# Two-layer modulated block stack: state-space scan, latent attention, pooling, MLP

A Trainium2 kernel in raw Bass, and a series of changes to it. Each change is traced through the code, then its result is given.

The kernel is written per engine, with every cross-engine order made by explicit semaphores. The SP streams weight panels through the two slots of `w_raw` and modulation rows through the two slots of `mod_rows`; the ACT and DVE split each panel into `w_hi` and `w_lo`, and the PE multiplies into the PSUM tensors `g[0]`, `g[1]`, `m01` and `pair`. In each layer a `mixer` walks slots, each taking at most one attention unit (head and chunk) and at most one slice of the state-space scan, the group norm or the pooling product. `block_product` computes most of the modulation values on the DVE in step with the panels, and `mod_step` tells the SP when a row slot may be reloaded.

## The inputs

The reference program's inputs, by name, type and shape:

~~~text
x: float32 [1, 512, 1024]
c: float32 [1, 1024]
ctx: float32 [1, 256, 1024]
c_ctx: float32 [1024]
mod_w: float32 [2, 1024, 6144]
mod_b: float32 [2, 6144]
norm1_w: float32 [2, 1024]
norm2_w: float32 [2, 1024]
w_in: float32 [2, 1024, 2092]
conv_w: float32 [2, 4, 896]
conv_b: float32 [2, 896]
dt_bias: float32 [2, 2, 6]
a_log: float32 [2, 2, 6]
ssd_d: float32 [2, 6]
ssd_norm_w: float32 [2, 384]
q_a_norm_w: float32 [2, 256]
w_q_b: float32 [2, 256, 576]
kv_a_norm_w: float32 [2, 256]
w_kv_b: float32 [2, 256, 768]
pool_w: float32 [2, 4, 64, 64]
pool_scale: float32 [2, 256]
w_out: float32 [2, 1024, 1024]
w_mlp1: float32 [2, 1024, 4096]
w_mlp2: float32 [2, 4096, 1024]
final_norm_w: float32 [1024]
~~~

## The kernel

This version passes the check below. Parts that the changes do not touch are left out, as marked.

~~~python
from contextlib import ExitStack
import concourse.bass as bass
from concourse import mybir
F32 = mybir.dt.float32
F32R = mybir.dt.float32r
BF16 = mybir.dt.bfloat16
ALU = mybir.AluOpType
ACT = mybir.ActivationFunctionType
AX = mybir.AxisListType
P = 128
D_MODEL, SEQ, CTX_LEN, DEPTH = 1024, 512, 256, 2
T = SEQ + CTX_LEN
KB = D_MODEL // P
EPS = 1e-6
HEADS, HD, GROUPS, STATE = 6, 64, 2, 128
INNER = HEADS * HD
GH = HEADS // GROUPS
GW = GH * HD
QK_NOPE, QK_ROPE, V_HEAD = 64, 32, 64
QK_DIM = QK_NOPE + QK_ROPE
LORA = 256
D_FF = 4 * D_MODEL
NCH = T // P
XCH = SEQ // P
GAP = 8
XO = GAP
CO = GAP + SEQ + GAP
ROW = CO + CTX_LEN + GAP
SPAN = CO + CTX_LEN - XO
B_MISC, B_KVA, B_XS, B_B, B_C, B_QA, B_Z, B_POOL = 0, 1, 3, 6, 8, 10, 12, 15
NBLK = 17
CTX_BLOCKS = B_C
B_ATT = B_KVA
IN_PANELS, OUT_PANELS, FF_GROUPS = NBLK, KB, 4
LAYER_PANELS = IN_PANELS + OUT_PANELS + FF_GROUPS * 2 * KB
MOD_PANELS = 6 * KB
SH1, SC1, G1, SH2, SC2, G2 = range(6)
MOD_EARLY = KB
MOD_START = KB
MOD_IN = 2 * KB
MOD_OUT = 2 * KB
MOD_PER_GROUP = MOD_PANELS // FF_GROUPS
FIRST_IN = MOD_START
FIRST_OUT = FIRST_IN + MOD_IN
FIRST_MLP = FIRST_OUT + MOD_OUT
PV = {}
_at = 0
for _name, _n in (("mod_b", 48), ("norm1", 8), ("norm2", 8), ("conv_w", 28), ("conv_b", 7), ("ssd_norm", 3),
                  ("qa_norm", 2), ("kva_norm", 2), ("pool_scale", 2), ("dt_bias", 12), ("a_log", 12), ("ssd_d", 6)):
    PV[_name] = (_at, _at + _n)
    _at += _n
NPV = _at
CV = {}
# ... lines 54 to 58 left out
NCV = _at
def part_columns(part):
    return ((0, SEQ), (XO, XO + SEQ)) if part == 0 else ((SEQ, T), (CO, CO + CTX_LEN))
def chunk_at(c):
    return XO + P * c if c < XCH else CO + P * (c - XCH)
def build(nc, panels, mod_early, mod_late, x_in, cond_in, cond_rows, params, final_w, consts, masks, wqb_in, wkvb_in, poolw_in, out):
    ctx = ExitStack()
    with ctx:
# ... lines 67 to 125 left out
        DTN = NCH * 2 * HEADS
# ... lines 127 to 129 left out
        g = [ctx.enter_context(nc.psum_tensor(f"g{i}", [P, 1024], F32)) for i in range(2)]
        m01 = ctx.enter_context(nc.psum_tensor("m01", [P, 1024], F32))
        pair = ctx.enter_context(nc.psum_tensor("pair", [P, 1024], F32))
        pd, pmod = pair[:, 0:512], pair[:, 512:1024]
        def sem(name):
            return ctx.enter_context(nc.semaphore(name))
# ... lines 136 to 150 left out
        both_layers = {n: sem(n) for n in added}
        def before(L, name):
            return L * added[name]
        names = ("gaps_zero", "conv_done", "tok_ready",
# ... lines 155 to 161 left out
        S = [{**both_layers, **{n: sem(f"{n}_{L}") for n in names}} for L in range(DEPTH)]
        block = ctx.enter_context(nc.Block())
        def c_(name, rows=slice(0, P)):
            return cst[rows, CV[name][0]:CV[name][1]]
        def p_(L, name, i=0, n=1):
            return par[:, L, PV[name][0] + i:PV[name][0] + i + n]
        ident, ones = c_("ident"), c_("ones")
        parts = (0, 1)
        def out_parts(L):
            return (0, 1) if L < DEPTH - 1 else (0,)
        def out_tokens(L):
            return T if L < DEPTH - 1 else SEQ
        def block_parts(L, blk):
            return (0, 1) if L < DEPTH - 1 or blk < CTX_BLOCKS else (0,)
        def span(L, blk):
            return SPAN if len(block_parts(L, blk)) > 1 else SEQ
        def ctx_seen(L, blk):
            return 1 + L * IN_PANELS + min(blk + 1, IN_PANELS if L < DEPTH - 1 else CTX_BLOCKS)
        RUN_OUT, RUN_MLP = [1, 2 + FF_GROUPS], [2, 3 + FF_GROUPS]
        NORM_RUN = [0, RUN_OUT[0], RUN_MLP[0] + FF_GROUPS - 1, RUN_OUT[1], RUN_MLP[1] + FF_GROUPS - 1]
        NORMS = 2 * DEPTH + 1
        first_panel = [L * LAYER_PANELS for L in range(DEPTH)]
        LAST_PANEL = DEPTH * LAYER_PANELS - 1
        CODES = ((B_KVA, "kva_norm"), (B_QA, "qa_norm"))
        MIX = (B_Z, B_Z + 1, B_Z + 2, B_ATT, B_ATT + 1, B_ATT + 2, B_POOL, B_POOL + 1)
        MIX_ORDER = (0, 1, 2, 6, 7, 3, 4, 5)
        def hb(c):
            return proj[:, B_XS:B_XS + 3, :].rearrange("p b w -> p (b w)")[:, c * INNER:(c + 1) * INNER]
        BACK = (5, 4, 3, 2, 1)
        FORW = (4, 5, 0, 1, 2, 3)
        def wanted(L):
            return [c for c in FORW if c < XCH or L < DEPTH - 1]
        def units(L):
            return [(h, c) for h in range(HEADS) for c in range(out_tokens(L) // P)]
        def slices(L):
            out = [("back", j, c) for j, c in enumerate(BACK)]
            seen = 0
            for j, c in enumerate(FORW):
                if c in wanted(L):
                    out += [("tiles0", j, c, seen), ("tiles1", j, c, seen), ("sum", j, c, seen), ("gate", j, c, seen)]
                    seen += 1
                else:
                    out.append(("state", j, c))
            return out + [("norm0",), ("norm1",), ("norm2",), ("pool0",), ("pool1",)]
        def slots(L):
            return range(max(len(units(L)) + 1, len(slices(L))))
        def kchunks(c):
            return range(NCH) if c < XCH else range(XCH, NCH)
        def prepares(L, t):
            us = units(L)
            if t < len(us) and us[t][0] + 1 < HEADS and us[t][1] < 2:
                return us[t][0] + 1, us[t][1]
            return None, None
        DTI = {n: i for i, ns in enumerate((("v",), ("mag",), ("e",), ("den",), ("s",), ("s2", "csn"), ("poly", "w"), ("dt",),
                                            ("adt",), ("ecs",))) for n in ns}
        def dv(name):
            return dts[:, DTI[name], :]
        def by_chunk(name):
            return dv(name).rearrange("p (c d h) -> p c d h", c=NCH, d=2)
        def by_dir(name):
            return dv(name).rearrange("p (d c h) -> p d c h", d=2, c=NCH)
        @block.sync
        def _(sp):
            def raw_dma(n, i=0, stride=0):
                sp.wait_ge(lo_ready, n - 1 + stride * i)
                sp.dma_start(w_raw[:, n % 2], panels[bass.ds(n + stride * i, 1)].rearrange("a p k n -> p (a k) n"))\
                  .then_inc(raw_loaded[n % 2], 16)
            def block_dma(q, i=0, stride=0):
                if q > 1:
                    sp.wait_ge(mod_step, q - 1 + stride * i)
                sp.dma_start(mod_rows[:, q % 2], mod_late[bass.ds(q + stride * i, 1)].rearrange("a p k -> p (a k)"))\
                  .then_inc(mod_loaded[q % 2], 16)
            def cond_dma():
                sp.dma_start(cond_b[:], cond_rows).then_inc(cond_loaded, 16)
            def early_dma(b):
                a, z = b * MOD_EARLY // 2, (b + 1) * MOD_EARLY // 2
                sp.dma_start(mod_raw[:, a:z], mod_early[a:z].rearrange("a p k n -> p a k n")).then_inc(early_loaded[b], 16)
            sp.dma_start(cond[:], cond_in).then_inc(cond_loaded, 16)
            cond_dma()
            block_dma(0)
            block_dma(1)
            sp.dma_start(cst[:], consts).then_inc(const_loaded, 16)
            sp.dma_start(msk[:], masks).then_inc(const_loaded, 16)
            sp.dma_start(par[:], params).then_inc(const_loaded, 16)
            sp.dma_start(fin_w[:], final_w).then_inc(const_loaded, 16)
            early_dma(0)
            block_dma(2)
            block_dma(3)
            sp.dma_start(xres[:], x_in).then_inc(x_loaded, 16)
            block_dma(4)
            block_dma(5)
            early_dma(1)
            for q in range(6, MOD_START):
                block_dma(q)
            for n in range(2):
                sp.dma_start(w_raw[:, n], panels[n]).then_inc(raw_loaded[n], 16)
            for n in range(2):
                raw_dma(2 + n)
                block_dma(FIRST_IN + n)
            with sp.Fori(0, MOD_IN // 2 - 1) as i:
                for n in range(2):
                    raw_dma(4 + n, i, 2)
                    block_dma(FIRST_IN + 2 + n, i, 2)
            raw_dma(IN_PANELS + 1)
            sp.wait_ge(S[0]["pool_sum"], 2)
            sp.wait_ge(S[0]["gated"], len(wanted(0)))
            cond_dma()
            with sp.Fori(0, OUT_PANELS // 2) as i:
                for n in range(2):
                    raw_dma(IN_PANELS + 2 + n, i, 2)
                    block_dma(FIRST_OUT + 2 * n, i, 4)
                    block_dma(FIRST_OUT + 2 * n + 1, i, 4)
            with sp.Fori(0, FF_GROUPS) as i:
                for j in range(2 * KB):
# ... lines 276 to 284 left out
            for k in range(0, KB, 2):
                sp.wait_ge(norm_hi, 2 * DEPTH * KB + k + 2)
                sp.dma_start(out[:, k:k + 2], xres[:, k:k + 2, 0:SEQ]).then_inc(out_stored, 16)
            sp.wait_ge(out_stored, 16 * KB // 2)
        @block.gpsimd
        def _(pool):
            chain = [0]
            def link(ins):
                chain[0] += 1
                ins.then_inc(pool_chain, 1)
                pool.wait_ge(pool_chain, chain[0])
# ... lines 296 to 301 left out
            def pooling(L, b):
# ... lines 303 to 306 left out
                pool.wait_ge(s["gaps_zero"], 3)
                pool.wait_ge(psum_free, 1 + first_panel[L] + IN_PANELS)
                pool.wait_ge(ctx_free, ctx_seen(L, blk))
                pool.wait_ge(mod_step, (FIRST_OUT if L == 0 else FIRST_MLP + MOD_PANELS))
                u = proj[:, blk, :]
                link(nc.gpsimd.tensor_tensor(pool_a[:, 1:end], u[:, 0:end - 1], u[:, 1:end], ALU.add))
# ... lines 313 to 327 left out
            def norm_ctx(v):
                a, z = SEQ, T
                pool.wait_ge(rstd_ready, v + 1)
                def scale(k):
                    if k >= 2:
                        pool.wait_ge(ctx_lo, KB * v + k - 1)
                    nc.gpsimd.tensor_tensor(tmp[:, k % 2, a:z], xres[:, k, a:z], rstd[:, a:z], ALU.mult).then_inc(ctx_scaled, 1)
                scale(0)
                for k in range(KB):
# ... lines 337 to 341 left out
            def query_weights(L):
                pool.wait_ge(panel_used, 1 + first_panel[L] + IN_PANELS)
                pool.dma_start(wqb[:], wqb_in[L]).then_inc(S[L]["q_loaded"], 16)
            def other_weights(L):
                if L:
                    pool.wait_ge(S[L - 1]["k_ready"], HEADS)
                    pool.wait_ge(S[L - 1]["v_ready"], before(L - 1, "v_ready") + NCH)
                    pool.wait_ge(S[L - 1]["pool_mm"], 2)
                pool.dma_start(wkvb[:], wkvb_in[L]).then_inc(S[L]["kv_loaded"], 16)
                pool.dma_start(poolw[:], poolw_in[L]).then_inc(S[L]["poolw_loaded"], 16)
            def ropes(L):
                s = S[L]
                R = slice(QK_NOPE, QK_DIM)
# ... lines 355 to 374 left out
        def _(act):
            A = nc.scalar.activation
            chain = [0]
            def link(ins):
                chain[0] += 1
                ins.then_inc(act_chain, 1)
                act.wait_ge(act_chain, chain[0])
            def hi_part(n, i=0, stride=0):
                act.wait_ge(raw_loaded[n % 2], 16 * (n // 2 + 1) + 8 * stride * i)
                if n > 1 or stride:
                    act.wait_ge(panel_used, 1 + n - 1 + stride * i)
                A(w_hi[:, n % 2], w_raw[:, n % 2], ACT.Copy).then_inc(hi_ready, 1)
            def square(run, m, W, n=None, i=0, stride=0):
                if n is not None:
                    act.wait_ge(psum_free, 1 + n + 1 + stride * i)
                if m >= 3:
                    act.wait_ge(sq_added, (KB - 1) * run + m - 2 + (KB - 1) * i)
                A(rstd[:, 0:W] if m == 0 else sq[:, m % 2, 0:W], xres[:, m, 0:W], ACT.Square).then_inc(sq_ready, 1)
            def norm_rstd(v, W):
                act.wait_ge(sum_ready, v + 1)
                link(A(rstd[:, 0:W], m01[:, 0:W], ACT.Ln, bias=eps[:], scale=1.0 / D_MODEL))
                A(rstd[:, 0:W], rstd[:, 0:W], ACT.Exp, scale=-0.5).then_inc(rstd_ready, 1)
# ... lines 397 to 409 left out
            def evacuate_in(n, blk, i=0, stride=0):
                act.wait_ge(panel_used, 1 + n + 1 + stride * i)
                A(proj[:, bass.ds(blk + stride * i, 1), XO:XO + SEQ] if stride else proj[:, blk, XO:XO + SEQ],
                  g[n % 2][:, 0:SEQ], ACT.Copy).then_inc(psum_free, 1)
# ... lines 414 to 423 left out
            def conv_last(L, b):
                s = S[L]
                act.wait_ge(s["conv_acc"], before(L, "conv_acc") + b + 1)
                to = XO + span(L, B_XS + b)
                A(proj[:, B_XS + b, XO:to], wide[:, b % 2, XO:to], ACT.Silu).then_inc(s["conv_done"], 1)
# ... lines 429 to 440 left out
            def code_rstd(L, j):
# ... lines 442 to 445 left out
                W = T if len(block_parts(L, CODES[j][0])) > 1 else SEQ
# ... lines 447 to 449 left out
            def copy_tok(L, c):
                act.wait_ge(S[L]["tok_tp"], before(L, "tok_tp") + c + 1)
                A(tok[:, c, :], m01[:, 0:5 * P], ACT.Copy).then_inc(S[L]["tok_ready"], 1)
            def gate_values(L, b):
                act.wait_ge(psum_free, 1 + first_panel[L] + B_Z + b + 1)
                act.wait_ge(ctx_free, ctx_seen(L, B_Z + b))
                to = XO + span(L, B_Z + b)
                A(proj[:, B_Z + b, XO:to], proj[:, B_Z + b, XO:to], ACT.Silu).then_inc(S[L]["z_done"], 1)
# ... lines 458 to 475 left out
            def mixer(L):
# ... lines 477 to 490 left out
                def copy_value(c):
                    act.wait_ge(s["v_ready"], before(L, "v_ready") + c + 1)
                    A(vtok[:, c, :], g[c % 2][:, 0:INNER], ACT.Copy).then_inc(s["v_done"], 1)
# ... lines 494 to 512 left out
                def prepare(h, stage):
                    if stage == 0:
                        act.wait_ge(s["q_ready"], h + 1)
                        if h >= 2:
                            act.wait_ge(s["s_ready"], nq * (h - 1))
                        A(qT[0:QK_DIM, h % 2, 0:n_out], g[1][0:QK_DIM, 0:n_out], ACT.Copy).then_inc(s["q_copied"], 1)
                        copy_swapped(h + 1, g[1][QK_DIM:P, 0:SEQ])
                    else:
                        act.wait_ge(s["k_ready"], h + 1)
                        A(kT[0:QK_NOPE, h % 2, 0:T], g[1][0:QK_NOPE, 0:T], ACT.Copy).then_inc(s["k_copied"], 1)
# ... lines 523 to 539 left out
                def group_rstd(srcs, n):
# ... lines 541 to 544 left out
                    link(ins)
                    A(rstd[:, 0:n_out], rstd[:, 0:n_out], ACT.Exp, scale=-0.5).then_inc(s["grstd_ready"], 1)
                def square(slot, b):
                    to = XO + span(L, B_Z + b)
                    return A(wide[:, slot, XO:to], proj[:, B_Z + b, XO:to], ACT.Square)
# ... lines 550 to 574 left out
                for t in slots(L):
# ... lines 576 to 580 left out
                    if t < len(us):
# ... lines 582 to 585 left out
                        A(Pm[:, t % 2, lo:T], g[0][:, lo:T], ACT.Exp, bias=sm[:, t % 2, 0:1], scale=float(QK_DIM) ** -0.5,
                          accum_out=sm[:, t % 2, 1:2]).then_inc(s["p_ready"], 1)
                    if t < len(sl):
                        slice_work(*sl[t])
# ... lines 590 to 592 left out
                def mix_hi(k):
                    for part in out_parts(L):
                        (a, z), (pa, pz) = part_columns(part)
                        ins = A(act_hi[:, k, a:z], proj[:, MIX[k], pa:pz], ACT.Copy)
                    ins.then_inc(s["mix_hi"], 1)
                if L == 0:
                    act.wait_ge(cond_loaded, 48)
                    A(cond_b[:], cond_b[:], ACT.Silu).then_inc(cond_ready, 1)
                act.wait_ge(s["pv_ready"], len(us))
                act.wait_ge(s["ssd_done"], 3)
# ... lines 603 to 635 left out
                else:
                    with act.Fori(0, FF_GROUPS - 1) as i:
                        group(i, 0, False)
                    group(0, S2 * (FF_GROUPS - 1), True)
            act.wait_ge(cond_loaded, 32)
            A(cond[:], cond[:], ACT.Silu).then_inc(cond_ready, 1)
            A(cond_b[:], cond_b[:], ACT.Silu).then_inc(cond_ready, 1)
            nc.scalar.preload_act_table_set("natural_log_exp_and_others")
            act.wait_ge(x_loaded, 16)
            act.wait_ge(cond_ready, 3)
            for m in range(KB):
                square(0, m, T)
            hi_part(0)
            hi_part(1)
            for L in range(DEPTH):
                first = first_panel[L]
                norm_rstd(2 * L, T)
                norm_apply(2 * L, L, 1)
                with act.Fori(0, CTX_BLOCKS // 4) as i:
# ... lines 655 to 672 left out
        def _(dve):
            TT, TS, STT = nc.vector.tensor_tensor, nc.vector.tensor_scalar, nc.vector.scalar_tensor_tensor
            chain = [0]
            def link(ins):
                chain[0] += 1
                ins.then_inc(dve_chain, 1)
                dve.wait_ge(dve_chain, chain[0])
            def lo_part(n, i=0, stride=0):
                dve.wait_ge(hi_ready, n + 1 + stride * i)
                TT(w_lo[:, n % 2], w_raw[:, n % 2], w_hi[:, n % 2].bitcast(F32), ALU.subtract).then_inc(lo_ready, 1)
            def modulation(L, seg0, seg1, used):
                dve.wait_ge(mod_step, used)
                dve.wait_ge(const_loaded, 64)
                for seg in range(seg0, seg1):
# ... lines 687 to 693 left out
            def make_gain(L, which):
                seg = (SC1 if which == 1 else SC2) * KB
                w = p_(L, "norm1" if which == 1 else "norm2", 0, KB).rearrange("p (m c) -> p m c", c=1).broadcast_to([P, KB, 2])
                link(STT(out=gain[:], in0=modv[:, L, seg:seg + KB, :], scalar=1.0, in1=w, op0=ALU.add, op1=ALU.mult))
            def add_square(run, m, W, i=0):
# ... lines 699 to 701 left out
                if m >= 2:
                    dve.wait_ge(sq_added, (KB - 1) * run + m - 1 + (KB - 1) * i)
                TT(rstd[:, 0:W], rstd[:, 0:W], sq[:, m % 2, 0:W], ALU.add).then_inc(sq_added, 1)
            def norm(v, L, which):
                shift = (SH1 if which == 1 else SH2) * KB
# ... lines 707 to 713 left out
                for k in range(KB):
# ... lines 715 to 717 left out
                    STT(out=act_lo[:, k, 0:SEQ], in0=tmp[:, k % 2, 0:SEQ], scalar=modv[:, L, shift + k, 0:1],
                        in1=act_hi[:, k, 0:SEQ].bitcast(F32), op0=ALU.add, op1=ALU.subtract).then_inc(norm_lo, 1)
            def evacuate_in(n, blk, L, i=0, stride=0):
                dve.wait_ge(panel_used, 1 + n + 1 + stride * i)
                nc.vector.tensor_copy(
                    proj[:, bass.ds(blk + stride * i, 1), CO:CO + CTX_LEN] if stride else proj[:, blk, CO:CO + CTX_LEN],
                    g[n % 2][:, SEQ:T]).then_inc(ctx_free, 1)
            def conv_taps(L, b):
                s = S[L]
                dve.wait_ge(s["conv_pre"], before(L, "conv_pre") + b + 1)
                n = span(L, B_XS + b)
                w = wide[:, b % 2, XO:XO + n]
# ... lines 730 to 735 left out
            def small(L):
                s = S[L]
                dve.wait_ge(s["dt_tp"], before(L, "dt_tp") + 1)
                link(TT(by_chunk("v").rearrange("p c d h -> p c (d h)"), pd[:, 0:DTN].rearrange("p (c j) -> p c j", c=NCH),
                        p_(L, "dt_bias", 0, 12).rearrange("p (c j) -> p c j", c=1).broadcast_to([P, NCH, 12]), ALU.add))
                dve.sem_inc(s["dt_pre"], 1)
                dve.wait_ge(s["dt_exp"], before(L, "dt_exp") + 2)
                link(TS(dv("den"), dv("e"), 2.0, None, ALU.add))
                link(nc.vector.reciprocal(dv("den"), dv("den")))
# ... lines 745 to 752 left out
                STT(out=dv("adt").rearrange("p (c j) -> p c j", c=NCH), in0=dv("dt").rearrange("p (c j) -> p c j", c=NCH),
                    scalar=-1.0, in1=a_exp[:, L, :].rearrange("p (c j) -> p c j", c=1).broadcast_to([P, NCH, 12]),
                    op0=ALU.mult, op1=ALU.mult).then_inc(s["adt_ready"], 1)
                dve.wait_ge(s["cs_ready"], before(L, "cs_ready") + 1)
                link(TS(dv("csn"), pd[:, 128:200], -1.0, None, ALU.mult))
                for d in range(2):
                    ins = TT(by_dir("w")[:, d], pd[:, 200:272].rearrange("p (c d h) -> p d c h", c=NCH, d=2)[:, d],
                             by_dir("csn")[:, d], ALU.add)
                ins.then_inc(s["cs_neg"], 1)
                dve.wait_ge(s["cs_exp"], before(L, "cs_exp") + 3)
                for d in range(2):
                    link(TT(by_dir("w")[:, d], by_dir("e")[:, d], by_chunk("dt").rearrange("p c d h -> p d c h")[:, d], ALU.mult))
            def per_head(ap):
                return ap.rearrange("p (h j) -> p h j", j=1).broadcast_to([P, HEADS, HD])
            def by_head(ap):
                return ap.rearrange("p (h j) -> p h j", j=HD)
# ... lines 769 to 777 left out
            def code_norm(L, j):
# ... lines 779 to 781 left out
                for b in range(2):
                    for part in block_parts(L, b0):
                        (a, z), (pa, pz) = part_columns(part)
                        ins = STT(out=proj[:, b0 + b, pa:pz], in0=proj[:, b0 + b, pa:pz], scalar=p_(L, w, b),
                                  in1=rstd[:, a:z], op0=ALU.mult, op1=ALU.mult)
                ins.then_inc(s["code_ready"], 1)
            def mixer(L):
                s = S[L]
# ... lines 790 to 795 left out
                def tiles(c, seen, gr):
                    dve.wait_ge(s["cb_ready"], seen + 1)
                    if seen:
                        dve.wait_ge(s["m_used"], seen)
                    for d in range(2):
                        dve.wait_ge(s["e_ready"], 4 * seen + 2 * gr + d + 1)
                        for hh in range(GH):
                            h = GH * gr + hh
                            ins = STT(out=M[:, gr, d, hh * P:(hh + 1) * P], in0=E[:, d, hh * P:(hh + 1) * P],
                                      scalar=by_chunk("dt")[:, c, d, h:h + 1], in1=pd[:, gr * P:(gr + 1) * P],
                                      op0=ALU.mult, op1=ALU.mult)
                        ins.then_inc(s["m_ready"], 1)
                    dve.wait_ge(s["m_ready"], 4 * seen + 2 * gr + 2)
                    TT(M[:, gr, 0], M[:, gr, 0], M[:, gr, 1], ALU.add).then_inc(s["m_sum"], 1)
                def forward(j, c):
                    dve.wait_ge(s["st_ready"], len(BACK) + j + 1)
                    if j == 0:
                        link(nc.vector.tensor_copy(hf[:], pd[:, 0:INNER]))
                    else:
                        link(TT(by_head(hf[:]), by_head(hf[:]), per_head(by_chunk("mag")[:, c, 0, :]), ALU.mult))
                        link(TT(hf[:], hf[:], pd[:, 0:INNER], ALU.add))
                    dve.sem_inc(s["hf_ready"], 1)
                    weigh(L, len(BACK) + j + 1)
                def group_norm(b):
                    dve.wait_ge(s["grstd_ready"], b + 1)
                    for part in out_parts(L):
                        (a, z), (pa, pz) = part_columns(part)
                        ins = STT(out=proj[:, B_Z + b, pa:pz], in0=proj[:, B_Z + b, pa:pz], scalar=p_(L, "ssd_norm", b),
                                  in1=rstd[:, a:z], op0=ALU.mult, op1=ALU.mult)
                    ins.then_inc(s["ssd_done"], 1)
                def slice_work(kind, *x):
# ... lines 827 to 841 left out
                    elif kind == "tiles1":
                        tiles(x[1], x[2], 1)
                    elif kind == "sum":
                        j, c, seen = x
                        y = ytok[:]
                        if seen:
                            dve.wait_ge(s["yt_ready"], seen)
                        link(TT(by_head(y), by_head(tok[:, c, 0:INNER]), per_head(p_(L, "ssd_d", 0, HEADS)), ALU.mult))
                        dve.wait_ge(s["yoff_ready"], seen + 1)
                        dve.wait_ge(s["m_used"], seen + 1)
                        for d in range(2):
                            if (d == 0 and j > 0) or (d == 1 and c < NCH - 1):
                                link(TT(by_head(E[:, d, :]), by_head(m01[:, 512 * d:512 * d + INNER]),
                                        per_head(by_dir("ecs")[:, d, c, :]), ALU.mult))
                                link(TT(y, y, E[:, d, :], ALU.add))
                        link(TT(y, y, pmod[:, 0:INNER], ALU.add))
                        dve.sem_inc(s["ytok_ready"], 1)
                    elif kind == "gate":
                        j, c, seen = x
                        if j < NCH - 1:
                            forward(j, c)
                    elif kind == "norm1":
                        group_norm(0)
                    elif kind == "norm2":
                        group_norm(1)
                        group_norm(2)
                def slice_end(kind, *x):
                    if kind == "gate":
                        j, c, seen = x
                        dve.wait_ge(s["yt_ready"], seen + 1)
                        dve.wait_ge(s["z_done"], before(L, "z_done") + 3)
                        zz = proj[:, B_Z:B_Z + 3, chunk_at(c):chunk_at(c) + P]
                        TT(zz, pmod[:, 0:3 * P].rearrange("p (b t) -> p b t", b=3), zz, ALU.mult).then_inc(s["gated"], 1)
                for t in slots(L):
                    if t < len(us):
                        lo = 0 if us[t][1] < XCH else SEQ
                        dve.wait_ge(s["s_ready"], t + 1)
                        link(nc.vector.tensor_reduce(sm[:, t % 2, 2:3], g[0][:, lo:T], AX.X, ALU.max))
                        TS(sm[:, t % 2, 0:1], sm[:, t % 2, 2:3], -float(QK_DIM) ** -0.5, None, ALU.mult).then_inc(s["max_ready"], 1)
                    if 1 <= t <= len(us):
                        h, c = us[t - 1]
# ... lines 883 to 902 left out
                                          g[1][:, 0:3 * P].rearrange("p (b t) -> p b t", b=3)).then_inc(s["at_dve"], 1)
                dve.wait_ge(s["at_ready"], nq)
                for n, k in enumerate(MIX_ORDER):
                    dve.wait_ge(s["mix_hi"], n + 1)
                    for part in out_parts(L):
                        (a, z), (pa, pz) = part_columns(part)
                        ins = TT(act_lo[:, k, a:z], proj[:, MIX[k], pa:pz], act_hi[:, k, a:z].bitcast(F32), ALU.subtract)
                    ins.then_inc(s["mix_lo"], 1)
            def block_product(q, i=0, stride=0):
                if q:
                    dve.wait_ge(mod_step, q + stride * i)
                dve.wait_ge(mod_loaded[q % 2], 16 * (q // 2 + 1) + 8 * stride * i)
                layer = int(q >= FIRST_MLP)
                m = q if q < FIRST_IN else q + KB if q < FIRST_MLP else q - FIRST_MLP
                for v in range(2):
                    total = modv[:, layer, bass.ds(m + stride * i, 1), v] if stride else modv[:, layer, m:m + 1, v]
                    ins = STT(out=mod_rows[:, q % 2] if v else pair[:], in0=mod_rows[:, q % 2], scalar=1.0, in1=cond_b[:, v],
                              op0=ALU.mult, op1=ALU.mult, accum_out=total)
                ins.then_inc(mod_step, 1)
            def add_gated(L, n, gate, m, i=0, stride=0):
                dve.wait_ge(panel_used, 1 + n + 1 + stride * i)
                for part in out_parts(L):
                    (a, z), _ = part_columns(part)
                    ins = STT(out=xres[:, m, a:z], in0=g[n % 2][:, a:z], scalar=modv[:, L, gate * KB + m, part:part + 1],
                              in1=xres[:, m, a:z], op0=ALU.mult, op1=ALU.add)
                ins.then_inc(psum_free, 1)
            def mlp(L):
# ... lines 930 to 966 left out
            dve.sem_inc(ctx_free, 1)
            nc.vector.memset(eps[:], EPS).then_inc(cond_ready, 1)
            dve.wait_ge(cond_ready, 3)
            for q in range(MOD_START - 2):
                block_product(q)
# ... lines 972 to 977 left out
            for L in range(DEPTH):
# ... lines 979 to 1006 left out
                if L == 0:
                    dve.wait_ge(cond_ready, 4)
                for j in range(OUT_PANELS):
                    if L == 0:
# ... lines 1011 to 1028 left out
        def _(pe):
# ... lines 1030 to 1066 left out
            def early_mod(q):
                for k in range(KB):
                    ins = mm(g[1][:, 2 * q:2 * q + 2], mod_raw[:, q, k, :], cond[:, k, :], start=(k == 0), stop=(k == KB - 1))
                ins.then_inc(mod_used, 1)
            def norm_sums(v):
                W = T if v < 2 * DEPTH - 1 else SEQ
# ... lines 1073 to 1076 left out
            def code_sums(L, j):
                s = S[L]
                pe.wait_ge(s["csq_ready"], before(L, "csq_ready") + j + 1)
                if j:
                    pe.wait_ge(s["crstd_ready"], 1)
# ... lines 1082 to 1085 left out
                ins.then_inc(s["csum_ready"], 1)
            def turn_chunk(L, c):
                s = S[L]
                pe.wait_ge(s["conv_done"], 5)
                if c:
                    pe.wait_ge(s["tok_ready"], c)
                else:
                    pe.wait_ge(s["crstd_ready"], 2)
                for b in range(5):
                    ins = nc.tensor.transpose(m01[:, b * P:(b + 1) * P], proj[:, B_XS + b, chunk_at(c):chunk_at(c) + P], ident)
                ins.then_inc(s["tok_tp"], 1)
            def mixer(L):
                s = S[L]
                n_out = out_tokens(L)
                first = first_panel[L]
                pe.wait_ge(psum_free, 1 + first + IN_PANELS)
                pe.wait_ge(ctx_free, ctx_seen(L, NBLK - 1))
                for c in range(NCH):
                    ins = nc.tensor.transpose(pd[:, 12 * c:12 * c + 12], proj[0:12, B_MISC, chunk_at(c):chunk_at(c) + P],
                                              ident[0:12, 0:12])
                ins.then_inc(s["dt_tp"], 1)
                def value(c):
                    if c >= 2:
                        pe.wait_ge(s["v_done"], c - 1)
                    for k in range(2):
                        ins = mm(g[c % 2][:, 0:INNER], proj[:, B_KVA + k, chunk_at(c):chunk_at(c) + P],
                                 wkvb[:, k, :].rearrange("p (h j) -> p h j", j=P)[:, :, QK_NOPE:P], start=(k == 0), stop=(k == 1))
                    ins.then_inc(s["v_ready"], 1)
                pe.wait_ge(s["kv_loaded"], 16)
                pe.wait_ge(s["code_ready"], 2)
                for c in range(3, NCH):
                    turn_chunk(L, c)
                    value(c - 3)
                pe.wait_ge(s["adt_ready"], before(L, "adt_ready") + 1)
                adt = by_chunk("adt")
                mm(pd[:, 128:164], c_("from"), adt[:, :, 0, :], start=True, stop=True)
                mm(pd[:, 164:200], c_("upto"), adt[:, :, 1, :], start=True, stop=True)
                mm(pd[:, 200:272], ones, dv("adt"), start=True, stop=True).then_inc(s["cs_ready"], 1)
                for c in range(3, NCH):
                    value(c)
                def prepare(h, stage):
                    if stage == 0:
                        for part in out_parts(L):
                            (a, z), (pa, pz) = part_columns(part)
                            for k in range(2):
                                ins = mm(g[1][:, a:z], wqb[:, k, h * P:(h + 1) * P], proj[:, B_QA + k, pa:pz],
                                         start=(k == 0), stop=(k == 1))
                        ins.then_inc(s["q_ready"], 1)
                    else:
                        pe.wait_ge(s["swapped"], h + 2)
                        for part in parts:
                            (a, z), (pa, pz) = part_columns(part)
                            for k in range(2):
                                ins = mm(g[1][0:QK_NOPE, a:z], wkvb[:, k, h * P:h * P + QK_NOPE], proj[:, B_KVA + k, pa:pz],
                                         start=(k == 0), stop=(k == 1))
                        ins.then_inc(s["k_ready"], 1)
                def bank_free(h, stage):
                    if stage == 0:
                        pe.wait_ge(s["swapped"], h + 2)
                    else:
                        pe.wait_ge(s["k_copied"], h + 1)
                def state(c, n, dst):
                    pe.wait_ge(s["xw_ready"], n + 1)
                    for gr in range(GROUPS):
                        ins = mm(dst[:, gr * GW:(gr + 1) * GW], tok[:, c, INNER + gr * P:INNER + (gr + 1) * P],
                                 xw[:, gr * GW:(gr + 1) * GW], start=True, stop=True)
                    ins.then_inc(s["st_ready"], 1)
                def tiles(c, seen, gr):
                    for d in range(2):
                        t = 4 * seen + 2 * gr + d
# ... lines 1156 to 1166 left out
                def group_sums(done):
                    for part in out_parts(L):
                        (a, z), (pa, pz) = part_columns(part)
                        mid = (pd, pmod)[part][:, 0:z - a]
                        w0, w1 = wide[:, 0, pa:pz], wide[:, 1, pa:pz]
                        if done == 0:
                            mm(m01[:, a:z], o, w0, start=True, stop=False)
                            mm(m01[:, a:z], o[lo, :], w1[lo], start=False, stop=True)
                            mm(mid[lo], o[:, 0:HD], w0, start=True, stop=False)
                            ins = mm(mid[lo], o[lo, 0:HD], w1[lo], start=False, stop=True)
                        else:
                            mm(mid[hi], o[hi, 0:HD], w1[hi], start=True, stop=False)
                            mm(mid[hi], o[:, 0:HD], w0, start=False, stop=True)
                            mm(m01[:, a:z], o[hi, :], w1[hi], start=True, stop=False)
                            ins = mm(m01[:, a:z], o, w0, start=False, stop=True)
                    ins.then_inc(s["gsum_ready"], 1)
                def slice_work(kind, *x):
# ... lines 1184 to 1195 left out
                    elif kind == "tiles0":
# ... lines 1197 to 1204 left out
                        if seen:
                            pe.wait_ge(s["ytok_ready"], seen)
                        tiles(c, seen, 0)
                    elif kind == "tiles1":
                        tiles(x[1], x[2], 1)
                    elif kind == "sum":
# ... lines 1211 to 1219 left out
                        ins.then_inc(s["yoff_ready"], 1)
                        pe.wait_ge(s["m_sum"], 2 * seen + 2)
                        if seen:
                            pe.wait_ge(s["gated"], seen)
                        for h in range(HEADS):
                            ins = mm(pmod[:, h * HD:(h + 1) * HD], M[:, h // GH, 0, (h % GH) * P:(h % GH + 1) * P],
                                     tok[:, c, h * HD:(h + 1) * HD], start=True, stop=True)
                        ins.then_inc(s["m_used"], 1)
                    elif kind == "gate":
                        j, c, seen = x
                        if j < NCH - 1:
                            state(c, len(BACK) + j, pd)
                    elif kind == "norm0":
                        pe.wait_ge(s["gsq_ready"], 1)
                        group_sums(0)
                    elif kind == "norm1":
                        pe.wait_ge(s["gsq_ready"], 2)
                        pe.wait_ge(s["grstd_ready"], 1)
                        group_sums(1)
                    elif kind in ("pool0", "pool1"):
                        b = int(kind[4:])
                        pe.wait_ge(s["pool_sum"], b + 1)
                        pe.wait_ge(s["poolw_loaded"], 16)
                        if b:
                            pe.wait_ge(s["pool_done"], 1)
                        else:
                            pe.wait_ge(s["grstd_ready"], 3)
                        for part in out_parts(L):
                            (a, z), (pa, pz) = part_columns(part)
                            ins = mm(m01[:, a:z], poolw[:, b, :], proj[:, B_POOL + b, pa:pz], start=True, stop=True)
                        ins.then_inc(s["pool_mm"], 1)
                def slice_end(kind, *x):
                    if kind == "gate":
                        j, c, seen = x
                        pe.wait_ge(s["ytok_ready"], seen + 1)
                        for b in range(3):
                            ins = nc.tensor.transpose(pmod[:, b * P:(b + 1) * P], ytok[:, b * P:(b + 1) * P], ident)
                        ins.then_inc(s["yt_ready"], 1)
                pe.wait_ge(s["q_loaded"], 16)
                pe.wait_ge(s["v_done"], NCH)
                for stage in range(2):
                    prepare(0, stage)
                pe.wait_ge(s["kr_rows"], 1)
                bank_free(0, 1)
                us = units(L)
                sl = slices(L)
                nq = n_out // P
                for t in slots(L):
                    if t < len(us):
                        h, c = us[t]
                        if t:
# ... lines 1271 to 1312 left out
            def norm_block(v):
                def ready(k):
                    pe.wait_ge(norm_lo, KB * v + k + 1)
                    if v < 2 * DEPTH - 1:
                        pe.wait_ge(ctx_lo, KB * v + k + 1)
                return ready
            def mix_block(L):
                def ready(k):
                    pe.wait_ge(S[L]["mix_lo"], k + 1)
                return ready
            pe.wait_ge(const_loaded, 64)
            pe.wait_ge(cond_ready, 3)
            for b in range(2):
                pe.wait_ge(early_loaded[b], 16)
                for q in range(b * MOD_EARLY // 2, (b + 1) * MOD_EARLY // 2):
                    early_mod(q)
            for L in range(DEPTH):
                first = first_panel[L]
                both = L < DEPTH - 1
                in0, out0, n0 = first, first + IN_PANELS, first + IN_PANELS + OUT_PANELS
                norm_sums(2 * L)
                def in_ctx(j):
                    return 1 + L * IN_PANELS + max(j - 1, 0)
# ... lines 1336 to 1352 left out
                    def hidden(k):
                        pe.wait_ge(hid_lo, L * FF_GROUPS * KB + k + 1 + KB * i)
# ... lines 1355 to 1361 left out
def kernel(**inputs):
# ... lines 1363 to 1367 left out
    def blocks(w):
        w = w.reshape(w.shape[:-1] + (w.shape[-1] // P, P))
        return np.moveaxis(w, -1, 0)
    def panel_stack(w):
        n = w.shape[1] // P
        return w.reshape(KB, P, n, P).transpose(2, 1, 0, 3)
# ... lines 1374 to 1400 left out
        def put(name, v):
            params[:, L, PV[name][0]:PV[name][1]] = v
# ... lines 1403 to 1415 left out
    def const(name, v, rows=slice(0, P)):
        consts[rows, CV[name][0]:CV[name][1]] = v
# ... lines 1418 to 1452 left out
    def lora(w):
        return w.reshape(DEPTH, 2, P, w.shape[-1]).transpose(0, 2, 1, 3)
# ... lines 1455 to 1459 left out
    for name in arrays:
        arrays[name] = np.ascontiguousarray(arrays[name])
        args.append(nc.dram_tensor(name, arrays[name].shape, mybir.dt.from_np(arrays[name].dtype), kind="ExternalInput").ap())
    args.append(nc.dram_tensor("out", (P, KB, SEQ), F32, kind="ExternalOutput").ap())
# ... lines 1464 to 1467 left out
~~~

## The check

Each version is built for the chip and then run in the instruction-level simulator with its race detector on. The run must end, and the outputs must be finite and agree with the reference within bounds. A version can fail by a data race (a PSUM bank conflict among them), a semaphore race, a deadlock, NaN or inf, wrong values, a read of memory that it has not written, or a refusal by the build. The simulator fills memory that was never written with NaN and refuses most reads of bytes that still belong to an earlier tile.

## Change 1, to the kernel above

~~~diff
--- before.py
+++ after.py
@@ -1139,6 +1139,22 @@
                                 ins = mm(g[1][0:QK_NOPE, a:z], wkvb[:, k, h * P:h * P + QK_NOPE], proj[:, B_KVA + k, pa:pz],
                                          start=(k == 0), stop=(k == 1))
                         ins.then_inc(s["k_ready"], 1)
+                pe.wait_ge(s["code_ready"], 2)
+                pe.wait_ge(s["q_loaded"], 16)
+                prepare(0, 0)
+                pe.wait_ge(s["kv_loaded"], 16)
+                for c in range(3, NCH):
+                    turn_chunk(L, c)
+                    value(c - 3)
+                    if c == 3:
+                        prepare(0, 1)
+                pe.wait_ge(s["adt_ready"], before(L, "adt_ready") + 1)
+                adt = by_chunk("adt")
+                mm(pd[:, 128:164], c_("from"), adt[:, :, 0, :], start=True, stop=True)
+                mm(pd[:, 164:200], c_("upto"), adt[:, :, 1, :], start=True, stop=True)
+                mm(pd[:, 200:272], ones, dv("adt"), start=True, stop=True).then_inc(s["cs_ready"], 1)
+                for c in range(3, NCH):
+                    value(c)
                 def bank_free(h, stage):
                     if stage == 0:
                         pe.wait_ge(s["swapped"], h + 2)
@@ -1229,6 +1245,13 @@
                         j, c, seen = x
                         if j < NCH - 1:
                             state(c, len(BACK) + j, pd)
+                def slice_end(kind, *x):
+                    if kind == "gate":
+                        j, c, seen = x
+                        pe.wait_ge(s["ytok_ready"], seen + 1)
+                        for b in range(3):
+                            ins = nc.tensor.transpose(pmod[:, b * P:(b + 1) * P], ytok[:, b * P:(b + 1) * P], ident)
+                        ins.then_inc(s["yt_ready"], 1)
                     elif kind == "norm0":
                         pe.wait_ge(s["gsq_ready"], 1)
                         group_sums(0)
@@ -1248,17 +1271,7 @@
                             (a, z), (pa, pz) = part_columns(part)
                             ins = mm(m01[:, a:z], poolw[:, b, :], proj[:, B_POOL + b, pa:pz], start=True, stop=True)
                         ins.then_inc(s["pool_mm"], 1)
-                def slice_end(kind, *x):
-                    if kind == "gate":
-                        j, c, seen = x
-                        pe.wait_ge(s["ytok_ready"], seen + 1)
-                        for b in range(3):
-                            ins = nc.tensor.transpose(pmod[:, b * P:(b + 1) * P], ytok[:, b * P:(b + 1) * P], ident)
-                        ins.then_inc(s["yt_ready"], 1)
-                pe.wait_ge(s["q_loaded"], 16)
                 pe.wait_ge(s["v_done"], NCH)
-                for stage in range(2):
-                    prepare(0, stage)
                 pe.wait_ge(s["kr_rows"], 1)
                 bank_free(0, 1)
                 us = units(L)
~~~

The PE's `mixer` gains a second run of the `turn_chunk`, `value` and `cs_ready` sequence, with `prepare(0, ...)` moved into it, and the `norm` and `pool` branches now sit under `slice_end`. Two things are to be checked: whether `tok_tp`, `v_ready` and `cs_ready` rise exactly as their consumers count, and whether `qT` and `kT` copies leave `g[1]` before `value` writes it.

The first run stays in place, and the added one repeats its counted steps. With `NCH` 6, `value` now raises `v_ready` twelve times in a layer, while `copy_value(c)` waits `before(L, "v_ready") + c + 1` and `other_weights` counts `NCH` per layer. `tok_tp` gets three more increments and `cs_ready` a second one. The counts exceed what the consumers expect.

The banks break first. The first run's `value(5)` waits `v_done` 4, so copies 0 to 3 are finished; copy 4 reads `g[0][:, 0:INNER]` once `v_ready` is 5. The PE's following waits are on `code_ready`, `q_loaded`, `kv_loaded`, `conv_done` and `tok_ready` 3. The second `value(0)` skips `if c >= 2:` and writes `g[0]`, unordered against copy 4. The Trainium skill's PSUM page says such accesses to one bank and quadrant collide without arbitration.

`g[1]` is open too: `prepare(0, 0)` does not wait for copy 5, and the second `value(1)` does not wait for `k_copied`. Copy 4's threshold, 5, comes before copy 5's, 6, so `g[0]` is met first.

Verdict: it fails with a data race.

Result: the version failed with a data race.

~~~text
PsumBankConflict: PSUM bank conflict (core 0): Activation READ(g0) and the earlier PE WRITE(g0) both use PSUM bank 0, partitions 0-31, and nothing orders them: the earlier instruction is PE instruction #951 and engine Activation is only synchronized with PE instructions through #939. Two engines may not access one 2048-byte PSUM bank within the same 32-partition quadrant at the same time, reads included and whether or not their bytes overlap (here partitions 0-127 on PE and 0-127 on Activation): the bank is one single-ported RAM per partition and the hardware does not arbitrate. On trn2 the NEFF runs to completion and NRT reports TRAINIUM_NC_ERROR_TYPE_PSUM_COLLISION (NRT_EXEC_COMPLETED_WITH_ERR, code 1004), a colliding read can return corrupted data and a colliding Activation or DVE write is mostly dropped; measured for every pairing of a PE write, an Activation read or write and a DVE read or write in one block, clean across quadrants and across banks. Order the two with a semaphore wait, or put them on different banks. (neuron-cc's scheduler fences such pairs, in a pass concourse does not run; Tile serializes the accesses to each PSUM bank.)
[cut]
~~~

## Change 2, to the kernel above

~~~diff
--- before.py
+++ after.py
@@ -202,7 +202,8 @@
                     seen += 1
                 else:
                     out.append(("state", j, c))
-            return out + [("norm0",), ("norm1",), ("norm2",), ("pool0",), ("pool1",)]
+            out += [("norm0",), ("norm1",), ("norm2",), ("pool0",), ("pool1",)]
+            return out
         def slots(L):
             return range(max(len(units(L)) + 1, len(slices(L))))
         def kchunks(c):
@@ -258,11 +259,13 @@
             for n in range(2):
                 raw_dma(2 + n)
                 block_dma(FIRST_IN + n)
-            with sp.Fori(0, MOD_IN // 2 - 1) as i:
+            with sp.Fori(0, (IN_PANELS - 1) // 2 - 1) as i:
                 for n in range(2):
                     raw_dma(4 + n, i, 2)
                     block_dma(FIRST_IN + 2 + n, i, 2)
             raw_dma(IN_PANELS + 1)
+            block_dma(FIRST_OUT - 2)
+            block_dma(FIRST_OUT - 1)
             sp.wait_ge(S[0]["pool_sum"], 2)
             sp.wait_ge(S[0]["gated"], len(wanted(0)))
             cond_dma()
~~~

The sync engine's first loop takes its trip count from `IN_PANELS` instead of `MOD_IN`, and two `block_dma` calls for `FIRST_OUT - 2` and `FIRST_OUT - 1` follow it. Two things are to be checked: whether `raw_dma` still issues each panel once and in order, and whether each `mod_late` block is loaded once, so that `mod_loaded` matches the counts `block_product` waits for.

`IN_PANELS` is 17 and `MOD_IN` is 16, so both trip counts are 7. Seven trips of `raw_dma(4 + n, i, 2)` load panels 4 to 17, and `raw_dma(IN_PANELS + 1)` loads 18. The panels are still issued once and in order.

`FIRST_IN` is 8 and `FIRST_OUT` is 24. The loop's `block_dma(FIRST_IN + 2 + n, i, 2)` already loads blocks 10 to 23, and the two new calls load 22 and 23 again. The reload of 23 writes `mod_rows[:, 1]` after waiting for `mod_step` 22, which covers products 0 to 21. `block_product(23)` reads that slot, its second product writes it in place, and only then does `mod_step` reach 24. The `raw_dma` in between waits `lo_ready` 17, raised by `lo_part(16)`, which the DVE issues before `block_product(23)`. The DMA write and the DVE write of `mod_rows[:, 1]` are a data race.

The reload of 22 also brings `mod_loaded[0]` to 13 * 16 = 208, the count `block_product(24)` takes as its own block. That product waits for `mod_step` 24, after block 23, so the race is met first.

Verdict: it fails with a data race.

Result: the version failed with a data race.

~~~text
RaceCondition: Single-core race (core 0)
WRITE(mod_rows_61) without proper synchronization with prior op WRITE(mod_rows_61) which is DVE instruction #136, but this WRITE is only synchronized with DVE instructions through #134. The current op is SDMA packets on HWDGE queue of SP (qSPDynamicHW) engines 0,1,2,3,4,5,6,7,8,9,10,11,12,13,14,15 (#53 on engine 0).
[cut]
~~~

## Change 3, to the kernel above

~~~diff
--- before.py
+++ after.py
@@ -642,7 +642,7 @@
             A(cond_b[:], cond_b[:], ACT.Silu).then_inc(cond_ready, 1)
             nc.scalar.preload_act_table_set("natural_log_exp_and_others")
             act.wait_ge(x_loaded, 16)
-            act.wait_ge(cond_ready, 3)
+            act.wait_ge(cond_ready, 2)
             for m in range(KB):
                 square(0, m, T)
             hi_part(0)
@@ -909,15 +909,13 @@
                         ins = TT(act_lo[:, k, a:z], proj[:, MIX[k], pa:pz], act_hi[:, k, a:z].bitcast(F32), ALU.subtract)
                     ins.then_inc(s["mix_lo"], 1)
             def block_product(q, i=0, stride=0):
-                if q:
-                    dve.wait_ge(mod_step, q + stride * i)
                 dve.wait_ge(mod_loaded[q % 2], 16 * (q // 2 + 1) + 8 * stride * i)
                 layer = int(q >= FIRST_MLP)
                 m = q if q < FIRST_IN else q + KB if q < FIRST_MLP else q - FIRST_MLP
                 for v in range(2):
                     total = modv[:, layer, bass.ds(m + stride * i, 1), v] if stride else modv[:, layer, m:m + 1, v]
-                    ins = STT(out=mod_rows[:, q % 2] if v else pair[:], in0=mod_rows[:, q % 2], scalar=1.0, in1=cond_b[:, v],
-                              op0=ALU.mult, op1=ALU.mult, accum_out=total)
+                    ins = STT(out=pair[:], in0=mod_rows[:, q % 2], scalar=1.0, in1=cond_b[:, v], op0=ALU.mult, op1=ALU.mult,
+                              accum_out=total)
                 ins.then_inc(mod_step, 1)
             def add_gated(L, n, gate, m, i=0, stride=0):
                 dve.wait_ge(panel_used, 1 + n + 1 + stride * i)
@@ -1321,7 +1319,7 @@
                     pe.wait_ge(S[L]["mix_lo"], k + 1)
                 return ready
             pe.wait_ge(const_loaded, 64)
-            pe.wait_ge(cond_ready, 3)
+            pe.wait_ge(cond_ready, 2)
             for b in range(2):
                 pe.wait_ge(early_loaded[b], 16)
                 for q in range(b * MOD_EARLY // 2, (b + 1) * MOD_EARLY // 2):
~~~

`block_product` drops its `mod_step` wait and sends both products to `pair`, and the ACT and PE waits on `cond_ready` fall from 3 to 2. Two things are to be checked: whether successive writes of `pair` are ordered without that wait, and whether `cond` and `eps` are complete before `early_mod` and `norm_rstd` read them.

Within one `block_product` the loop over `v` issues two `STT` instructions with `out=pair[:]`, and no wait stands between them. `mod_step` is raised by the second alone, and the remaining wait, on `mod_loaded`, counts DMA. The Trainium skill's page "VectorE: DVE Perf Modes" says the gap between two DVE instructions is not a data-visibility fence. In block 0 the second write of `pair` is therefore unordered with the first, a data race. The sums leave through `accum_out=total`, at a different `modv` column for each `v`, so the sums do not depend on what `pair` holds; the check counts the overlap all the same.

For `eps`, the SP sends `xres` after `block_dma(3)` has waited `mod_step` 2, and those products follow `dve.wait_ge(cond_ready, 3)`. The ACT waits `x_loaded` 16, so `eps` is complete.

The PE has only `const_loaded` 64 in front. Its `cond_ready` 2 is met by the memset and one Silu, or by both Silus, a semaphore race. The constant loads are issued after block 0's load, and the check meets `pair` first.

Verdict: it fails with a data race.

Result: the version failed with a data race.

~~~text
RaceCondition: Single-core race (core 0)
WRITE(pair) without proper synchronization with prior op WRITE(pair) which is DVE instruction #2, but this WRITE is only synchronized with DVE instructions through #1.
Prior Instruction I-2860 : DVE TensorScalarPtr wait:S[mod_loaded0]>=16 out=[dt.float32@pair_set:[[1024, 128], [1, 1024]], dt.float32@modv_69_set:[[192, 128], [2, 1]]] in=[dt.float32@mod_rows_61_set:[[2048, 128], [1, 1024]], 1, dt.float32@cond_b_82_set:[[2048, 128], [1, 1024]]] op0=AluOpType.mult reverse0=False op1=AluOpType.mult reverse1=False apply_transpose=False is_tensor_scalar_addr=False is_scalar_tensor_tensor=True is_tensor_tensor_scan=False negate_second_output=False 
[cut]
~~~

## Change 4, to the kernel above

~~~diff
--- before.py
+++ after.py
@@ -37,8 +37,8 @@
 SH1, SC1, G1, SH2, SC2, G2 = range(6)
 MOD_EARLY = KB
 MOD_START = KB
-MOD_IN = 2 * KB
-MOD_OUT = 2 * KB
+MOD_IN = IN_PANELS + 1
+MOD_OUT = 2 * (OUT_PANELS - 1)
 MOD_PER_GROUP = MOD_PANELS // FF_GROUPS
 FIRST_IN = MOD_START
 FIRST_OUT = FIRST_IN + MOD_IN
@@ -187,6 +187,12 @@
         MIX_ORDER = (0, 1, 2, 6, 7, 3, 4, 5)
         def hb(c):
             return proj[:, B_XS:B_XS + 3, :].rearrange("p b w -> p (b w)")[:, c * INNER:(c + 1) * INNER]
+        def swapped_rows(n):
+            return (rstd if n else wide[:, 0])[QK_NOPE:QK_DIM, 0:SEQ]
+        def at_bank(c):
+            return g[c % 2][:, 512 * (c // 2 % 2):512 * (c // 2 % 2) + INNER]
+        def value_bank(c):
+            return g[0][:, 512 * (c % 2):512 * (c % 2) + INNER]
         BACK = (5, 4, 3, 2, 1)
         FORW = (4, 5, 0, 1, 2, 3)
         def wanted(L):
@@ -1139,6 +1145,22 @@
                                 ins = mm(g[1][0:QK_NOPE, a:z], wkvb[:, k, h * P:h * P + QK_NOPE], proj[:, B_KVA + k, pa:pz],
                                          start=(k == 0), stop=(k == 1))
                         ins.then_inc(s["k_ready"], 1)
+                pe.wait_ge(s["code_ready"], 2)
+                pe.wait_ge(s["q_loaded"], 16)
+                prepare(0, 0)
+                pe.wait_ge(s["kv_loaded"], 16)
+                for c in range(3, NCH):
+                    turn_chunk(L, c)
+                    value(c - 3)
+                    if c == 3:
+                        prepare(0, 1)
+                pe.wait_ge(s["adt_ready"], before(L, "adt_ready") + 1)
+                adt = by_chunk("adt")
+                mm(pd[:, 128:164], c_("from"), adt[:, :, 0, :], start=True, stop=True)
+                mm(pd[:, 164:200], c_("upto"), adt[:, :, 1, :], start=True, stop=True)
+                mm(pd[:, 200:272], ones, dv("adt"), start=True, stop=True).then_inc(s["cs_ready"], 1)
+                for c in range(3, NCH):
+                    value(c)
                 def bank_free(h, stage):
                     if stage == 0:
                         pe.wait_ge(s["swapped"], h + 2)
@@ -1229,6 +1251,13 @@
                         j, c, seen = x
                         if j < NCH - 1:
                             state(c, len(BACK) + j, pd)
+                def slice_end(kind, *x):
+                    if kind == "gate":
+                        j, c, seen = x
+                        pe.wait_ge(s["ytok_ready"], seen + 1)
+                        for b in range(3):
+                            ins = nc.tensor.transpose(pmod[:, b * P:(b + 1) * P], ytok[:, b * P:(b + 1) * P], ident)
+                        ins.then_inc(s["yt_ready"], 1)
                     elif kind == "norm0":
                         pe.wait_ge(s["gsq_ready"], 1)
                         group_sums(0)
@@ -1248,17 +1277,7 @@
                             (a, z), (pa, pz) = part_columns(part)
                             ins = mm(m01[:, a:z], poolw[:, b, :], proj[:, B_POOL + b, pa:pz], start=True, stop=True)
                         ins.then_inc(s["pool_mm"], 1)
-                def slice_end(kind, *x):
-                    if kind == "gate":
-                        j, c, seen = x
-                        pe.wait_ge(s["ytok_ready"], seen + 1)
-                        for b in range(3):
-                            ins = nc.tensor.transpose(pmod[:, b * P:(b + 1) * P], ytok[:, b * P:(b + 1) * P], ident)
-                        ins.then_inc(s["yt_ready"], 1)
-                pe.wait_ge(s["q_loaded"], 16)
                 pe.wait_ge(s["v_done"], NCH)
-                for stage in range(2):
-                    prepare(0, stage)
                 pe.wait_ge(s["kr_rows"], 1)
                 bank_free(0, 1)
                 us = units(L)
~~~

`MOD_IN` and `MOD_OUT` are redefined from the panel counts, three helpers are added, and the PE's `mixer` gains another `turn_chunk` and `value` sequence and a moved `slice_end`. Two things are to be checked: whether the sync loops issue every panel and modulation block exactly once under the new constants, and whether `tok_tp`, `v_ready` and `cs_ready` rise exactly as their consumers count.

`MOD_IN` becomes 18 and `MOD_OUT` 14, so `FIRST_OUT` is 26 and `FIRST_MLP` stays 40. The first SP loop makes 18 // 2 - 1 = 8 trips. Its blocks run from 10 to 25, which fits `FIRST_OUT`. Its panels, `raw_dma(4 + n, i, 2)`, run from 4 to 19, and the unchanged `raw_dma(IN_PANELS + 1)` then loads 18 again.

Both loads of panel 18 write `w_raw[:, 0]`. The load of 19 waited `lo_ready` 18 and the reload waits 17, so panels up to 17 are split; in slot 0 that proves nine loads, `raw_loaded[0]` 144. The first load of 18 is the tenth, 160. The Trainium skill's DMA page says that two DMAs on one queue start in order, but their writes need not finish in order. The reload is a data race, and it also lifts the count to 176, which `hi_part(20)` takes for panel 20.

The PE's code holds twelve increments of `v_ready` in a layer, and its second `value(0)` has no wait for the copy of chunk 4 before it writes `g[0]`. That lies in `mixer`, behind `psum_free` 18 for all 17 input panels, and the check meets the panel reload first.

Verdict: it fails with a data race.

Result: the version failed with a data race.

~~~text
RaceCondition: Single-core race (core 0)
WRITE(w_raw_56) without proper synchronization with prior op WRITE(w_raw_56) that updates raw_loaded0 to 160, but this WRITE only waited on raw_loaded0 >= 144. Both are SDMA packets (numbered per (queue, engine) ring, over the whole run, in the order their producers registered them): prior is packets on HWDGE queue of SP (qSPDynamicHW) engines 0,1,2,3,4,5,6,7,8,9,10,11,12,13,14,15 (#51 on engine 0); current is packets on HWDGE queue of SP (qSPDynamicHW) engines 0,1,2,3,4,5,6,7,8,9,10,11,12,13,14,15 (#55 on engine 0): same ring (engine 0), but no packet from #51 up to (not including) #55 carrie [cut]
[cut]
~~~

## Change 5, to the kernel above

~~~diff
--- before.py
+++ after.py
@@ -1321,7 +1321,7 @@
                     pe.wait_ge(S[L]["mix_lo"], k + 1)
                 return ready
             pe.wait_ge(const_loaded, 64)
-            pe.wait_ge(cond_ready, 3)
+            pe.wait_ge(cond_ready, 2)
             for b in range(2):
                 pe.wait_ge(early_loaded[b], 16)
                 for q in range(b * MOD_EARLY // 2, (b + 1) * MOD_EARLY // 2):
~~~

The PE's wait on `cond_ready` before `early_mod` is lowered from 3 to 2, while the ACT and DVE waits stay at 3. Two things are to be checked: whether the Silu of `cond` is complete whichever two of the ACT and DVE increments bring `cond_ready` to 2, and whether no PE instruction depends on the third increment without another wait ordering it.

Three instructions raise `cond_ready` at the start: the ACT's Silu of `cond`, its Silu of `cond_b`, and the DVE's memset of `eps`. The ACT issues the Silu of `cond` first, and the Trainium skill's PSUM page calls the ScalarE queue strict FIFO. A count of 2 is then the memset with the Silu of `cond`, or the two Silus. `cond` is complete either way.

`early_mod` reads `mod_raw`, behind `early_loaded[b]`, and `cond`; it reads neither `cond_b` nor `eps`. On a chip these products would get the right operands.

The check, however, also fails a semaphore race. The wait in front, `const_loaded` 64, counts four DMAs that the SP issues before `block_dma(2)`, its first wait on `mod_step`, so passing it says nothing about the DVE or the ACT. Nothing orders the memset against either Silu. The PE's wait for 2 can pass after the DVE's increment and the first ACT one, or after both ACT ones: two different sets of instructions satisfy one wait.

Verdict: it fails with a semaphore race.

Result: the version failed with a semaphore race.

~~~text
SemaphoreRace: PE (I-5874) waits for semaphore $114 cond_ready >= 2, which can be met by DVE (I-2857) (incremented it to 1), Activation (I-880) (incremented it to 2) and also by Activation (I-880) (incremented it to 2), Activation (I-881) (incremented it to 3): on hardware the wait may pass after either.
~~~

## Change 6, to the kernel above

~~~diff
--- before.py
+++ after.py
@@ -642,7 +642,7 @@
             A(cond_b[:], cond_b[:], ACT.Silu).then_inc(cond_ready, 1)
             nc.scalar.preload_act_table_set("natural_log_exp_and_others")
             act.wait_ge(x_loaded, 16)
-            act.wait_ge(cond_ready, 3)
+            act.wait_ge(cond_ready, 2)
             for m in range(KB):
                 square(0, m, T)
             hi_part(0)
~~~

The ACT's wait on `cond_ready` before the first `square` calls is lowered from 3 to 2, while the PE and DVE waits stay at 3. Two things are to be checked: whether the DVE memset of `eps` is ordered before the Ln in `norm_rstd` by other semaphores, and whether every ACT instruction past the wait is safe whichever two increments satisfied it.

The DVE runs the memset of `eps`, then `dve.wait_ge(cond_ready, 3)`, then `block_product(0)` and `block_product(1)`, which raise `mod_step` to 1 and 2. On the SP, `block_dma(2)` waits `mod_step` 1 and `block_dma(3)` waits 2, and both stand before the load of `xres`. The Trainium skill's DMA page says that a semaphore wait happens on the issuing sequencer before dispatch, so that load starts after both products. The ACT waits `x_loaded` 16 in the line above the changed one. The memset is therefore complete before the first `square`, and before the Ln that reads `eps`.

Up to that point `cond_ready` has three increments: the Silu of `cond`, the Silu of `cond_b` and the memset. The DVE's wait for 3 lies on the same chain, so all three have landed when the ACT reaches its wait. The count is 3 there, no choice of two increments is left open, and both Silus are done. The `square` calls read `xres`, which `x_loaded` covers. The fourth increment is issued by the ACT itself, later, in layer 0's `mixer`.

Verdict: it passes the check.

Result: the version passed the check.
